# A change to a kernel

A Trainium2 kernel in Tile. Each change is traced through the code before it is run; then its result is given, and at the end why.

## The inputs

From the reference program:

~~~python
D_MODEL = 1024
BATCH = 1
SEQ = 128
DEPTH = 2
DEC_BATCH = 1
DEC_SEQ = 512
PAST_LEN = 256
GRID_W = 64
H_A = 4
DH_A = 64
W_A = H_A * 2 * DH_A
H_B = 8
P_B = 64
G_B = 2
N_B = 64
DI_B = H_B * P_B
CONV_K = 5
CONV_DIM = DI_B + 2 * G_B * N_B
SSD_CHUNK = 128
H_C = 8
DH_C = 64
W_C = H_C * DH_C
NA_KH = 8
NA_KW = 16
N_BRANCH = 3
ROPE_BASE = 10000.0
Q_BLOCK = 128
EPS = 1e-6
IN_SIZES = (W_A, W_A, W_A, W_A,
            DI_B, CONV_DIM, 2 * H_B,
            W_C, W_C, W_C, W_C,
            N_BRANCH * D_MODEL)
IN_COLS = sum(IN_SIZES)
kernel_name = 'hybrid_diffattn_ssd_natten_prefix_step'
_first_inputs = setup_inputs
_narrow_inputs = setup_inputs
~~~

The reference program's inputs, by name, type and shape:

~~~text
x_prompt: float32 [1, 128, 1024]
x_sample: float32 [1, 512, 1024]
cache_diff_k: float32 [1, 2, 256, 4, 128]
cache_diff_v: float32 [1, 2, 256, 4, 128]
cache_na_k: float32 [1, 2, 256, 8, 64]
cache_na_v: float32 [1, 2, 256, 8, 64]
state_ssd: float32 [1, 2, 2, 8, 64, 64]
c: float32 [1, 1024]
c_ctx: float32 [1024]
norm_g: float32 [2, 1024]
w_ada: float32 [2, 1024, 3072]
b_ada: float32 [2, 3072]
w_in: float32 [2, 1024, 8464]
lam_q1: float32 [2, 64]
lam_k1: float32 [2, 64]
lam_q2: float32 [2, 64]
lam_k2: float32 [2, 64]
diff_subln_g: float32 [2, 128]
conv_w: float32 [2, 5, 768]
conv_b: float32 [2, 768]
dt_bias: float32 [2, 2, 8]
a_log: float32 [2, 2, 8]
d_skip: float32 [2, 2, 8]
ssd_norm_g: float32 [2, 512]
na_rpb: float32 [2, 8, 15, 31]
w_br_a: float32 [2, 512, 1024]
w_br_b: float32 [2, 512, 1024]
w_br_c: float32 [2, 512, 1024]
w_out: float32 [2, 1024, 1024]
final_g: float32 [1024]
~~~

## The kernel

This version passes the check below. Parts that the changes do not touch are left out, as marked.

~~~python
from contextlib import ExitStack
from itertools import chain
import math
import numpy as np
import concourse.bass as bass
import concourse.tile as tile
from concourse import mybir
F32 = mybir.dt.float32
F32R = mybir.dt.float32r
AF = mybir.ActivationFunctionType
ALU = mybir.AluOpType
AX = mybir.AxisListType
PSUM = bass.MemoryType.PSUM
DRAM = bass.MemoryType.DRAM
DEPTH = 2
NT = 640
EPS = 1e-6
NEG = -1e30
SWAP = [(i + 16) % 32 for i in range(32)]
CA_Q, CA_K, CA_V, CA_G = 0, 512, 1024, 1536
CB_Z, CB_X, CB_DT = 2048, 2560, 3328
CC_Q, CC_K, CC_V, CC_G = 3344, 3856, 4368, 4880
C_M = 5392
FEAT = [c + 128 * i for c, n in ((CB_X, 6), (CA_K, 4), (CA_Q, 4), (CA_G, 4), (CC_V, 4), (CC_K, 4), (CC_Q, 4), (CC_G, 4), (C_M, 24))
        for i in range(n)]
FEAT_AT = {c: i for i, c in enumerate(FEAT)}
LA = ((), (0, 1), (2, 3), (4, 5, 6, 7))
LC = ((), (0,), (1,), (2, 3, 4, 5, 6, 7))
MA = ((), (0,), (1,), (2, 3))
M_ID, M_TF, M_TB, M_LE, M_GE, M_ONE = range(6)
def host_layout(inp):
    f = np.float32
    a = {}
    A = np.ascontiguousarray
    x = np.concatenate([inp["x_prompt"][0], inp["x_sample"][0]], axis=0)
    a["x"] = A(x.T.reshape(8, 128, NT))
    w = np.asarray(inp["w_in"]).reshape(DEPTH, 8, 128, -1)
# ... lines 38 to 69 left out
    for v in range(3):
        i = [0, 1, 3][v]
        for c16 in range(16):
            col = 16 * i + c16
            s0 = min(max(col - 8, 0), 48)
            for kb in range(4):
                for kc in range(8):
                    k = 8 * first[v][kb] + kc
                    if s0 <= k < s0 + 16:
                        tab[:, c16, :, v, kb, :, kc] = rpb[:, :, :, k - col + 15]
    a["rpb"] = tab
# ... lines 81 to 93 left out
OUTS = {
# ... lines 95 to 101 left out
class Net:
    def __init__(self, nc, tc, a, o, dump=None):
        self.nc, self.tc, self.a, self.o = nc, tc, a, o
        self.dump = dump or (lambda *_: None)
    def pool(self, name, bufs=1, side="right", space=None):
        kw = dict(name=name, bufs=bufs, reuse_waits="tile")
        if space is None:
            kw["side"] = side
        else:
            kw["space"] = space
        return self.tc.tile_pool(**kw)
    def dma(self, out, in_):
        self.nc.sync.dma_start(out=out, in_=in_)
    def weights(self, src, k, n):
        nc = self.nc
        view = lambda t: t[:, 0:k * n].rearrange("p (k n) -> p k n", k=k)
        raw = view(self.wraw.tile([128, 1056], F32, tag="raw", name="raw"))
        self.dma(raw, src)
        hi = view(self.whi.tile([128, 1056], F32R, tag="hi", name="hi"))
        lo = view(self.wlo.tile([128, 1056], F32R, tag="lo", name="lo"))
        nc.scalar.activation(hi, raw, AF.Copy)
        nc.vector.tensor_tensor(out=lo, in0=raw, in1=hi, op=ALU.subtract)
        next(self.side, None)
        return hi, lo
    def w_part(self, l, m, part):
        return self.weights(self.a["w_feat"][l, m, :, 4 * part:4 * part + 4], 4, 128)
    def w_in(self, l, c):
        return self.weights(self.a["w_feat"][l, FEAT_AT[c]], 8, 128)
    def bank(self):
        return self.mm.tile([128, 512], F32, tag="mm", name="mm")
    def feat(self, w, rhs, evac, m=0, halves=(0, 1), part=None):
# ... lines 133 to 135 left out
        K = len(rhs)
        for half in halves:
            ps = self.bank()[:, 0:320]
            for k in range(K):
                wh, wl = (t[:, k, m * 128:(m + 1) * 128] for t in w)
                rh, rl = (t[:, half * 320:(half + 1) * 320] for t in rhs[k])
                for n, (s, r) in enumerate(((wh, rh), (wh, rl), (wl, rh))):
                    nc.tensor.matmul(ps, lhsT=s, rhs=r, start=(k == 0 and n == 0), stop=(k == K - 1 and n == 2))
            evac(half, ps)
    def tok(self, w, t, n):
        nc = self.nc
        ps = self.bank()[:, 0:n]
        for k in range(8):
            hi, lo = w[k // 4]
            th, tl = (x[:, t * 128:(t + 1) * 128] for x in self.h[k])
            wh, wl = hi[:, k % 4, 0:n], lo[:, k % 4, 0:n]
            for q, (s, r) in enumerate(((th, wh), (th, wl), (tl, wh))):
                nc.tensor.matmul(ps, lhsT=s, rhs=r, start=(k == 0 and q == 0), stop=(k == 7 and q == 2))
        return ps
    def rstd(self, pool, ps, scale, n, eps_scale=1.0):
        nc = self.nc
        v = pool.tile([128, n], F32, tag=f"rv{n}", name="rv")
        nc.vector.tensor_scalar(out=v, in0=ps, scalar1=scale, scalar2=EPS, op0=ALU.mult, op1=ALU.add)
        r = pool.tile([128, n], F32, tag=f"rs{n}", name="rs")
        nc.gpsimd.tensor_tensor(out=r, in0=v, in1=self.mhalf[:, 0:n], op=ALU.pow)
        return r
    def diag(self, d, r):
        for t in range(5):
            self.nc.vector.tensor_scalar(out=d[:, t * 128:(t + 1) * 128], in0=self.ident, scalar1=r[:, t:t + 1],
                                         scalar2=None, op0=ALU.mult)
    def colsum(self, ps, sq, n0):
        for t in range(5):
            self.nc.tensor.matmul(ps[:, n0 + t:n0 + t + 1], lhsT=sq[:, t * 128:(t + 1) * 128], rhs=self.ones[:, 0:1],
                                  start=True, stop=True)
    def load(self, names):
        for k in names:
            self.sm[k] = self.const.tile(list(self.a[k].shape), F32, name=k)
            self.dma(self.sm[k], self.a[k])
    def load_first(self):
# ... lines 175 to 181 left out
        self.mhalf = c.tile([128, 8], F32, name="mhalf")
        nc.vector.memset(self.mhalf, -0.5)
        self.sc = c.tile([128, 8, 32], F32, name="sc")
        nc.vector.memset(self.sc, 0.0)
        th = c.tile([128, 8, 2], F32, name="cth")
        nc.scalar.activation(th, cc, AF.Tanh, scale=0.5)
        nc.vector.tensor_scalar(out=th, in0=th, scalar1=0.5, scalar2=0.5, op0=ALU.mult, op1=ALU.add)
        nc.vector.tensor_tensor(out=self.sc[:, :, 0:2], in0=th, in1=cc, op=ALU.mult)
    def load_rest(self):
        nc, c = self.nc, self.const
        self.load(["conv_w", "conv_b", "dt_bias", "a_log", "d_skip", "lam", "subln", "ssd_g", "final_g", "rope"])
        self.rope = self.sm["rope"]
        self.trir = c.tile([128, 2, 128], F32R, name="trir")
        nc.vector.tensor_copy(self.trir, self.masks[:, M_TF:M_TB + 1, :])
    def ada_part(self, src, bias, dst, raws, p, pp):
        nc = self.nc
        ps = pp.tile([128, 512], F32, tag="ada", name="ada")[:, 0:256]
# ... lines 199 to 205 left out
        sb = p.tile([128, 256], F32, tag="asb", name="asb", bufs=1)
        nc.scalar.activation(sb, ps, AF.Copy)
        pt = pp.tile([128, 512], F32, tag="ada", name="adat").rearrange("p (b n) -> p b n", b=4)
        for b in range(2):
            nc.tensor.transpose(pt[:, b, :], sb[:, b * 128:(b + 1) * 128], self.ident)
        nc.vector.tensor_tensor(out=dst.rearrange("p (g b) e -> p b g e", b=2),
                                in0=pt[:, 0:2, :].rearrange("p b (g c) -> p b g c", g=4)[:, :, :, 0:2],
                                in1=bias.rearrange("p (g b) -> p b g", b=2).unsqueeze(3).to_broadcast([128, 2, 4, 2]), op=ALU.add)
    def ada(self, l, out, raws, p, pp):
        nc = self.nc
        for c in range(2):
            t = self.const.tile([128, 2, 4, 2], F32, name=f"ss{l}{c}")
            bias = p.tile([128, 8], F32, tag="ab", name="ab", bufs=1)
            nc.vector.tensor_copy(bias.rearrange("p (s b) -> p s b", s=2),
                                  self.sm["b_ada"][:, l, 0:16].rearrange("p (s c b) -> p s c b", s=2, c=2)[:, :, c])
            yield from self.ada_part(
                lambda k: self.a["w_ada"][l, 0:2, k, :, 512 * c:512 * c + 512].rearrange("s p n -> p s n"), bias,
                t.rearrange("p s b e -> p (s b) e"), raws, p, pp)
            ng = self.sm["norm_g"][:, l, 4 * c:4 * c + 4].unsqueeze(2).to_broadcast([128, 4, 2])
            nc.vector.scalar_tensor_tensor(out=t[:, 1], in0=t[:, 1], scalar=1.0, in1=ng, op0=ALU.add, op1=ALU.mult)
            out.append(t)
    def ada_gate(self, l, out, raws, p, pp):
        g = self.const.tile([128, 8, 2], F32, name=f"gate{l}")
        yield from self.ada_part(lambda k: self.a["w_ada"][l, 2, k].rearrange("p (s n) -> p s n", s=2),
                                 self.sm["b_ada"][:, l, 16:24], g, raws, p, pp)
        self.nc.vector.tensor_scalar(out=g, in0=g, scalar1=0.5, scalar2=None, op0=ALU.mult)
        out.append(g)
    def rms_x(self, x, half, pool, pp):
        nc = self.nc
        h0 = half * 320
        h = slice(h0, h0 + 320)
        acc = pool.tile([128, 320], F32, tag="acc", name="acc", bufs=2)
        nc.scalar.activation(acc, x[0][:, h], AF.Square)
        for k in range(1, 8):
            sq = pool.tile([128, 320], F32, tag="sq", name="sq", bufs=2)
            nc.scalar.activation(sq, x[k][:, h], AF.Square)
            nc.vector.tensor_tensor(out=acc, in0=acc, in1=sq, op=ALU.add)
        at = (0, 128, 192)
        ps = pp.tile([128, 512], F32, tag="ms", name="ms", bufs=1)
        v = pool.tile([128, 3], F32, tag="v", name="v", bufs=2)
        r = pool.tile([128, 3], F32, tag="r", name="r", bufs=2)
        for i, c in enumerate(at):
            nc.tensor.matmul(ps[:, i:i + 1], lhsT=acc[:, c:c + 128], rhs=self.ones[:, 0:1], start=True, stop=True)
        nc.vector.tensor_scalar(out=v, in0=ps[:, 0:3], scalar1=1.0 / 1024, scalar2=EPS, op0=ALU.mult, op1=ALU.add)
        nc.gpsimd.tensor_tensor(out=r, in0=v, in1=self.mhalf[:, 0:3], op=ALU.pow)
        rb = pp.tile([128, 512], F32, tag="rb", name="rb", bufs=2)[:, 0:320]
        d = pool.tile([128, 320], F32, tag="d", name="d", bufs=2)
        for i, c in enumerate(at):
            own = slice(0, 128) if i < 2 else slice(64, 128)
            nc.vector.tensor_scalar(out=d[:, c + own.start:c + 128], in0=self.ident[:, own], scalar1=r[:, i:i + 1], scalar2=None,
                                    op0=ALU.mult)
        nc.tensor.matmul(rb, lhsT=self.ones, rhs=d, start=True, stop=True)
        return rb
    def norm(self, l, x, half, ss, p, pp):
        self.norm_part(l, x, half, ss, self.rms_x(x, half, p, pp), range(8), p)
    def norm_part(self, l, x, half, ss, rb, ks, p):
        nc = self.nc
        h = slice(half * 320, half * 320 + 320)
        for k in ks:
            t = p.tile([128, 320], F32, tag="t", name="t", bufs=4)
            nc.vector.tensor_tensor(out=t, in0=x[k][:, h], in1=rb, op=ALU.mult)
            for e, s in (((0, slice(0, 128)), (1, slice(128, 320))) if half == 0 else ((1, slice(0, 320)),)):
                nc.scalar.activation(t[:, s], t[:, s], AF.Identity, scale=ss[k // 4][:, 1, k % 4, e:e + 1],
                                     bias=ss[k // 4][:, 0, k % 4, e:e + 1])
            hi, lo = self.h[k]
            nc.scalar.activation(hi[:, h], t, AF.Copy)
            nc.vector.tensor_tensor(out=lo[:, h], in0=t, in1=hi[:, h], op=ALU.subtract)
    def gate_in(self, l, c, p):
        nc = self.nc
        th = p.tile([128, NT], F32, tag="gate", name="gate")
        def evac(half, ps):
            t = th[:, half * 320:half * 320 + 320]
            nc.scalar.activation(t, ps, AF.Tanh, scale=0.5)
            nc.vector.scalar_tensor_tensor(out=t, in0=t, scalar=1.0, in1=ps, op0=ALU.add, op1=ALU.mult)
        self.feat(self.w_in(l, c), self.h, evac)
        return th
    def put_y(self, m, y):
        nc = self.nc
        hi, lo = self.y[m]
        nc.scalar.activation(hi, y, AF.Copy)
        nc.vector.tensor_tensor(out=lo, in0=y, in1=hi, op=ALU.subtract)
    def diff_v(self, l, hp, p):
        nc, a, o = self.nc, self.a, self.o
        vh = p.tile([128, 6, 256], F32R, tag="vh", name="vh")
        vl = p.tile([128, 6, 256], F32R, tag="vl", name="vl")
        vx = p.tile([128, 256], F32, tag="vx", name="vx")
        vr = p.tile([128, 2, 256], F32, tag="vr", name="vr")
        self.dma(vr, a["cvd"][l, :, :, hp * 256:(hp + 1) * 256])
        nc.scalar.activation(vh[:, 4:6, :], vr, AF.Copy)
        nc.vector.tensor_tensor(out=vl[:, 4:6, :], in0=vr, in1=vh[:, 4:6, :], op=ALU.subtract)
        w = [self.weights(a["w_v"][l, hp, i], 4, 256) for i in range(2)]
        for t in range(5):
            ps = self.tok(w, t, 256)
            if t == 0:
                nc.scalar.activation(vx, ps, AF.Copy)
                self.dma(o["nvd"][l, :, hp * 256:(hp + 1) * 256], vx)
            else:
                nc.scalar.activation(vh[:, t - 1, :], ps, AF.Copy)
                nc.vector.tensor_tensor(out=vl[:, t - 1, :], in0=ps, in1=vh[:, t - 1, :], op=ALU.subtract)
        return vh, vl, vx
    def diff_prep(self, l, p, cp):
        nc = self.nc
        lam_init = 0.8 - 0.6 * math.exp(-0.3 * l)
        lm = p.tile([128, 8], F32, name="lm")
        lt = p.tile([128, 2, 64], F32, name="lt")
        lv = self.sm["lam"][:, l]
        nc.vector.tensor_tensor(out=lt, in0=lv[:, 0:2], in1=lv[:, 2:4], op=ALU.mult)
        nc.vector.tensor_reduce(out=lm[:, 0:2], in_=lt, axis=AX.X, op=ALU.add)
        nc.scalar.activation(lm[:, 2:4], lm[:, 0:2], AF.Exp)
        nc.vector.tensor_tensor(out=lm[:, 4:5], in0=lm[:, 3:4], in1=lm[:, 2:3], op=ALU.subtract)
        nc.vector.tensor_scalar(out=lm[:, 5:6], in0=lm[:, 4:5], scalar1=-lam_init, scalar2=None, op0=ALU.add)
        sg = cp.tile([128, 1], F32, tag="sg", name="sg")
        nc.vector.tensor_scalar(out=sg, in0=self.sm["subln"][:, l:l + 1], scalar1=0.5 * (1.0 - lam_init), scalar2=None,
                                op0=ALU.mult)
        return lm[:, 5:6], sg
    def lat_part(self, half):
        return (slice(128, 320), slice(0, 192)) if half == 0 else (slice(0, 320), slice(192, 512))
    def rope_in(self, l, c, out, ctx, p):
        nc = self.nc
        def evac(half, ps):
            s, d = self.lat_part(half)
            n = d.stop - d.start
            if half == 0:
                nc.scalar.activation(ctx, ps[:, 0:128], AF.Copy)
            sh = p.tile([128, 320], F32, tag="sh", name="sh", bufs=2)[:, 0:n]
            nc.vector.tensor_tensor(out=out[:, d], in0=ps[:, s], in1=self.rope[:, 0, d], op=ALU.mult)
            nc.vector.stream_shuffle(sh, ps[:, s], mask=SWAP)
            nc.gpsimd.tensor_tensor(out=sh, in0=sh, in1=self.rope[:, 1, d], op=ALU.mult)
            nc.vector.tensor_tensor(out=out[:, d], in0=out[:, d], in1=sh, op=ALU.add)
        self.feat(self.w_in(l, c), self.h, evac)
    def diff_kq(self, l, h, p):
        nc, a, o = self.nc, self.a, self.o
        half = (slice(0, 64), slice(64, 128))
        ks = [p.tile([128, 768], F32R, tag=f"ks{m}", name="ks", bufs=2) for m in range(2)]
        qh = [p.tile([128, 512], F32R, tag=f"qh{m}", name="qh", bufs=2) for m in range(2)]
        ql = [p.tile([128, 512], F32R, tag=f"ql{m}", name="ql", bufs=2) for m in range(2)]
        kx = p.tile([128, 128], F32, tag="kx", name="kx", bufs=2)
        qx = p.tile([128, 128], F32, tag="qx", name="qx", bufs=2)
        kr = p.tile([128, 768], F32, tag="kr", name="kr")
        self.dma(kr[:, 512:768], a["ckd"][l, h])
        self.rope_in(l, CA_K + 128 * h, kr[:, 0:512], kx, p)
        self.dma(o["nkd"][l, h], kx)
        for m in range(2):
            own, other = half[m], half[1 - m]
            nc.scalar.activation(ks[m][own, :], kr[own, :], AF.Copy)
            nc.vector.tensor_tensor(out=ks[m][other, :], in0=kr[own, :], in1=ks[m][own, :], op=ALU.subtract)
        qr = p.tile([128, 512], F32, tag="qr", name="qr")
        self.rope_in(l, CA_Q + 128 * h, qr, qx, p)
        for m in range(2):
            qd = p.tile([128, 512], F32, tag="qd", name="qd", bufs=2)
            self.dma(qd[half[0], :], qr[half[m], :])
            self.dma(qd[half[1], :], qr[half[m], :])
            nc.scalar.activation(qh[m], qd, AF.Copy)
            nc.vector.tensor_tensor(out=ql[m], in0=qd, in1=qh[m], op=ALU.subtract)
        return ks, qh, ql, kx, qx
    def diff_attn(self, l, h, v, kq, nlam, p, cp, ps, pp, after_ctx):
        nc = self.nc
        half = (slice(0, 64), slice(64, 128))
        j = h % 2
        vh, vl, vx = v
        ks, qh, ql, kx, qx = kq
        of = cp.tile([128, NT], F32, tag="of", name="of", bufs=4)
        zz = cp.tile([128, 5, 2], F32, tag="zz", name="zz", bufs=2)
        def soft(s, n, t):
            st = p.tile([128, 4], F32, tag="st", name="st", bufs=3)
            e = [p.tile([128, 768], F32, tag=f"e{m}", name="e", bufs=1)[:, 0:n] for m in range(2)]
            nc.vector.tensor_reduce(out=st[:, 0:2], in_=s, axis=AX.X, op=ALU.max)
            nc.vector.tensor_scalar(out=st[:, 0:2], in0=st[:, 0:2], scalar1=-0.125, scalar2=None, op0=ALU.mult)
            for m in range(2):
                nc.scalar.activation(e[m], s[:, m], AF.Exp, bias=st[:, m:m + 1], scale=0.125, accum_out=zz[:, t, m:m + 1])
            nc.vector.reciprocal(st[:, 2:3], zz[:, t, 1:2])
            nc.vector.tensor_scalar(out=st[:, 3:4], in0=st[:, 2:3], scalar1=zz[:, t, 0:1], scalar2=nlam, op0=ALU.mult,
                                    op1=ALU.mult)
            nc.vector.scalar_tensor_tensor(out=e[0], in0=e[1], scalar=st[:, 3:4], in1=e[0], op0=ALU.mult, op1=ALU.add)
            return e[0]
        def bank3():
            return ps.tile([128, 1536], F32, tag="s", name="s")
        s = bank3().rearrange("p (b n) -> p b n", b=3)[:, 0:2, 0:128]
        for m in range(2):
            nc.tensor.matmul(s[:, m, :], lhsT=qx[half[m], :], rhs=kx[half[m], :], start=True, stop=True)
        e = soft(s, 128, 0)
        pt = pp.tile([128, 4, 128], F32, tag="t", name="t")
        nc.tensor.transpose(pt[:, 0, :], e, self.ident)
        px = p.tile([128, 128], F32, tag="px", name="px")
        nc.scalar.activation(px, pt[:, 0, :], AF.Copy)
        ov = pp.tile([128, 512], F32, tag="o", name="o")
        nc.tensor.matmul(ov[:, 0:128], lhsT=vx[:, j * 128:(j + 1) * 128], rhs=px, start=True, stop=True)
        nc.scalar.activation(of[:, 0:128], ov[:, 0:128], AF.Copy)
        after_ctx()
        for qp in range(2):
            ph = p.tile([128, 6, 256], F32R, tag="ph", name="ph")
            pl = p.tile([128, 6, 256], F32R, tag="pl", name="pl")
            for qi in range(2):
                qt = 2 * qp + qi
                s = bank3()
                for m in range(2):
                    for c0, n in (((0, 512), (512, 256)), ((0, 256), (256, 512)))[m]:
                        for i, q in enumerate((qh[m], ql[m])):
                            nc.tensor.matmul(s[:, m * 768 + c0:m * 768 + c0 + n], lhsT=q[:, qt * 128:(qt + 1) * 128],
                                             rhs=ks[m][:, c0:c0 + n], start=(i == 0), stop=(i == 1))
                e = soft(s.rearrange("p (m n) -> p m n", m=2), 768, 1 + qt)
                for b in range(2):
                    pt = pp.tile([128, 4, 128], F32, tag="t", name="t")
                    for i in range(3):
                        kt = 3 * b + i
                        nc.tensor.transpose(pt[:, i, :], e[:, kt * 128:(kt + 1) * 128], self.ident)
                    dst = (slice(None), slice(3 * b, 3 * b + 3), slice(qi * 128, qi * 128 + 128))
                    nc.scalar.activation(ph[dst], pt[:, 0:3, :], AF.Copy)
                    nc.vector.tensor_tensor(out=pl[dst], in0=pt[:, 0:3, :], in1=ph[dst], op=ALU.subtract)
            ov = pp.tile([128, 512], F32, tag="o", name="o")
            for kt in range(6):
                sv = slice(j * 128, (j + 1) * 128)
                for n, (x, q) in enumerate(((vh, ph), (vh, pl), (vl, ph))):
                    nc.tensor.matmul(ov[:, 0:256], lhsT=x[:, kt, sv], rhs=q[:, kt, :], start=(kt == 0 and n == 0),
                                     stop=(kt == 5 and n == 2))
            nc.scalar.activation(of[:, 128 + qp * 256:384 + qp * 256], ov[:, 0:256], AF.Copy)
        return of, zz
    def diff_norm(self, att, cp, pp):
        nc = self.nc
        of, zz = att
        sq = cp.tile([128, NT], F32, tag="diag", name="sq")
        nc.scalar.activation(sq, of, AF.Square)
        ov = pp.tile([128, 512], F32, tag="o", name="o")
        self.colsum(ov, sq, 0)
        rz = cp.tile([128, 5], F32, tag="rz", name="rz")
        nc.vector.reciprocal(rz, zz[:, :, 0])
        ms = cp.tile([128, 5], F32, tag="ms", name="ms")
# ... lines 433 to 436 left out
        d = cp.tile([128, NT], F32, tag="diag", name="diag")
        self.diag(d, r)
        return d
    def diff_out(self, l, h, att, d, g, sg, pp):
        nc = self.nc
        of, zz = att
        for half in range(2):
            ps = pp.tile([128, 512], F32, tag="o", name="o")[:, 0:320]
            nc.tensor.matmul(ps, lhsT=self.ones, rhs=d[:, half * 320:(half + 1) * 320], start=True, stop=True)
            t = of[:, half * 320:half * 320 + 320]
            nc.vector.scalar_tensor_tensor(out=t, in0=t, scalar=sg, in1=ps, op0=ALU.mult, op1=ALU.mult)
        nc.gpsimd.tensor_tensor(out=of, in0=of, in1=g, op=ALU.mult)
        self.dump(f"ya{l}_{h}", of)
        self.put_y(h, of)
    def ssd(self, l):
        nc, a, o, sm = self.nc, self.a, self.o, self.sm
        with ExitStack() as es:
            p = es.enter_context(self.pool("ssd"))
            pa = es.enter_context(self.pool("ps_a", space=PSUM))
            def bank(tag, bufs=1):
                return pa.tile([128, 512], F32, tag=tag, name=tag, bufs=bufs)
            cw = p.tile([128, 6, 5], F32, name="cw")
            cb = p.tile([128, 6], F32, name="cb")
            nc.vector.tensor_scalar(out=cw, in0=sm["conv_w"][:, l], scalar1=0.5, scalar2=None, op0=ALU.mult)
            nc.vector.tensor_scalar(out=cb, in0=sm["conv_b"][:, l], scalar1=0.5, scalar2=None, op0=ALU.mult)
            gz = p.tile([128, 4], F32, name="gz")
            nc.vector.tensor_scalar(out=gz, in0=sm["ssd_g"][:, l], scalar1=0.5, scalar2=None, op0=ALU.mult)
            ds = p.tile([128, 8], F32, name="ds")
            nc.vector.tensor_tensor(out=ds, in0=sm["d_skip"][:, l, 0:8], in1=sm["d_skip"][:, l, 8:16], op=ALU.add)
            xt = p.tile([128, 5, 512], F32, name="xt")
            bt = p.tile([128, 5, 128], F32, name="bt")
            bf = p.tile([128, NT], F32, name="bf")
            cf = p.tile([128, NT], F32, name="cf")
            sz = p.tile([128, 5, 512], F32, name="sz")
            dt = p.tile([128, 5, 16], F32, name="dt")
            with self.pool("conv") as q:
                pads = [None] * 4
                def xbc(m, half, w):
                    if half == 0:
                        pad = pads[m % 4] = self.stage.tile([128, 648], F32, tag=("th", "ac")[m % 2], name="pad")
                        for s in ((0, 2), (130, 134), (646, 648)):
                            nc.gpsimd.memset(pad[:, s[0]:s[1]], 0.0)
                    pad = pads[m % 4]
                    def evac_sum(half, ps):
                        t = self.pre[m]
                        for s, d in ((((0, 128), (2, 130)), ((128, 320), (134, 326))) if half == 0 else (((0, 320), (326, 646)),)):
                            nc.vector.tensor_tensor(out=pad[:, d[0]:d[1]], in0=ps[:, s[0]:s[1]],
                                                    in1=t[:, 320 * half + s[0]:320 * half + s[1]], op=ALU.add)
                    def evac(half, ps):
                        if half == 0:
                            nc.scalar.activation(pad[:, 2:130], ps[:, 0:128], AF.Copy)
                            nc.scalar.activation(pad[:, 134:326], ps[:, 128:320], AF.Copy)
                        else:
                            nc.scalar.activation(pad[:, 326:646], ps, AF.Copy)
                    if l == 0:
                        self.feat(w, self.h, evac_sum, halves=(half,), part=1)
# ... lines 493 to 498 left out
                for m in range(6):
                    if m < 3:
                        xbc(m, 1, w3[m])
                    else:
                        w = load(m)
                        xbc(m, 0, w)
                        xbc(m, 1, w)
                    pad = pads[m % 4]
                    if m < 4:
                        v = q.tile([128, NT], F32, tag="v", name="v", bufs=2)
                    else:
                        v = (bf, cf)[m - 4]
                    for s0, d0, n in ((0, 0, 128), (132, 128, 512)):
                        nc.vector.tensor_scalar(out=v[:, d0:d0 + n], in0=pad[:, s0:s0 + n], scalar1=cw[:, m, 0:1],
                                                scalar2=cb[:, m:m + 1], op0=ALU.mult, op1=ALU.add)
                        for k in range(1, 5):
                            nc.vector.scalar_tensor_tensor(out=v[:, d0:d0 + n], in0=pad[:, s0 + k:s0 + k + n],
                                                           scalar=cw[:, m, k:k + 1], in1=v[:, d0:d0 + n],
                                                           op0=ALU.mult, op1=ALU.add)
                    th = q.tile([128, NT], F32, tag="cth", name="cth", bufs=2)
                    nc.scalar.activation(th, v, AF.Tanh)
                    nc.vector.scalar_tensor_tensor(out=v, in0=th, scalar=1.0, in1=v, op0=ALU.add, op1=ALU.mult)
                    self.dump(f"u{l}_{m}", v)
                    if m < 5:
# ... lines 523 to 532 left out
            for i in range(2):
                w = [self.weights(a["w_z"][l, i, e], 4, 264) for e in range(2)]
                for t in range(5):
                    ps = self.tok(w, t, 264)
                    d = sz[:, t, i * 256:(i + 1) * 256]
                    nc.scalar.activation(d, ps[:, 0:256], AF.Tanh, scale=0.5)
                    nc.vector.scalar_tensor_tensor(out=d, in0=d, scalar=1.0, in1=ps[:, 0:256], op0=ALU.add, op1=ALU.mult)
                    nc.vector.tensor_tensor(out=dt[:, t, i * 8:(i + 1) * 8], in0=ps[:, 256:264],
                                            in1=sm["dt_bias"][:, l, i * 8:(i + 1) * 8], op=ALU.add)
            ab = p.tile([128, 5, 16], F32, name="ab")
            nc.vector.scalar_tensor_tensor(out=ab, in0=dt, scalar=-1.0, in1=dt, op0=ALU.mult, op1=ALU.max)
            nc.scalar.activation(ab, ab, AF.Exp, scale=-1.0)
            sr = p.tile([128, 5, 16], F32, name="sr")
            nc.vector.tensor_scalar(out=sr, in0=ab, scalar1=2.0, scalar2=None, op0=ALU.add)
            nc.vector.reciprocal(sr, sr)
            nc.vector.tensor_tensor(out=sr, in0=sr, in1=ab, op=ALU.mult)
            s2 = p.tile([128, 5, 16], F32, name="s2")
# ... lines 550 to 557 left out
            aa = p.tile([128, 16], F32, name="aa")
            nc.scalar.activation(aa, sm["a_log"][:, l], AF.Exp)
            la = p.tile([128, 5, 16], F32, name="la")
            nc.vector.scalar_tensor_tensor(out=la, in0=dt, scalar=-1.0, in1=aa.unsqueeze(1).to_broadcast([128, 5, 16]),
                                           op0=ALU.mult, op1=ALU.mult)
            lh = p.tile([128, 5, 16], F32R, name="lh")
            ll = p.tile([128, 5, 16], F32R, name="ll")
            nc.vector.tensor_copy(lh, la)
            nc.vector.tensor_tensor(out=ll, in0=la, in1=lh, op=ALU.subtract)
            dps = bank("t")
            for kind, mask in enumerate((M_TF, M_TB, M_LE, M_GE, M_ONE, M_ONE)):
                d = kind % 2
                nc.tensor.matmul(dps[:, kind * 40:kind * 40 + 40], lhsT=self.masks[:, mask, :],
                                 rhs=la[:, :, d * 8:d * 8 + 8], start=True, stop=True)
            ex = p.tile([128, 6, 5, 8], F32, name="ex")
            nc.scalar.activation(ex.rearrange("p a b c -> p (a b c)"), dps[:, 0:240], AF.Exp)
            wd = p.tile([128, 2, 5, 8], F32, name="wd")
            for d in range(2):
                nc.vector.tensor_tensor(out=wd[:, d], in0=ex[:, d], in1=dt[:, :, d * 8:d * 8 + 8], op=ALU.mult)
            dd = p.tile([128, 2, 5, 4], F32, name="dd")
            nc.vector.tensor_copy(dd[0:64], ex[0:64, 4:6, :, 0:4])
            nc.vector.tensor_copy(dd[64:128], ex[64:128, 4:6, :, 4:8])
            hs = p.tile([128, 4, 2, 256], F32, name="hs")
            self.dma(hs[:, 0, 0, :], a["st"][l, :, 0, :])
            self.dma(hs[:, 3, 1, :], a["st"][l, :, 1, :])
            def states(c, d):
                xw = p.tile([128, 8, 64], F32, tag="xw", name="xw", bufs=2)
                nc.gpsimd.tensor_tensor(out=xw, in0=xt[:, c].rearrange("p (h e) -> p h e", h=8),
                                        in1=wd[:, d, c].unsqueeze(2).to_broadcast([128, 8, 64]), op=ALU.mult)
                s = bank("t")
                for g in range(2):
                    nc.tensor.matmul(s[64 * g:64 * g + 64, 0:256], lhsT=bt[:, c, 64 * g:64 * g + 64],
                                     rhs=xw[:, 4 * g:4 * g + 4].rearrange("p h e -> p (h e)"), start=True, stop=True)
                return s[:, 0:256]
            for d in range(2):
                s = states(0, d)
                so = p.tile([128, 256], F32, tag="so", name="so")
# ... lines 595 to 607 left out
            for c in range(5):
                tk = slice(c * 128, (c + 1) * 128)
                cps = pa.tile([128, 2, 512], F32, tag="w", name="w")
                for g in range(2):
                    nc.tensor.matmul(cps[:, g, 0:128], lhsT=bf[64 * g:64 * g + 64, tk], rhs=cf[64 * g:64 * g + 64, tk],
                                     start=True, stop=True)
                cbf = p.tile([128, 2, 128], F32, tag="cbf", name="cbf")
                cbb = p.tile([128, 2, 128], F32, tag="cbb", name="cbb")
# ... lines 616 to 620 left out
                for g in range(2):
                    sg = bank("g")
                    for d in range(2):
                        for i, src in enumerate((lh, ll)):
                            rh = p.tile([128, 4, 128], F32R, tag=f"rh{i}", name="rh", bufs=2)
# ... lines 626 to 629 left out
                            else:
                                for r in range(4):
                                    nc.scalar.activation(rh[:, r], (le, ge)[d], AF.Copy, scale=lv[:, r:r + 1])
                            nc.tensor.matmul(sg, lhsT=self.trir[:, d, :], rhs=rh.rearrange("p h n -> p (h n)"),
                                             start=(d == 0 and i == 0), stop=(d == 1 and i == 1))
                    ee = p.tile([128, 4, 128], F32, tag="ee", name="ee", bufs=2)
                    nc.scalar.activation(ee.rearrange("p h n -> p (h n)"), sg, AF.Exp)
                    ma = p.tile([128, 4, 128], F32, tag="ma", name="ma", bufs=2)
                    for r in range(4):
                        h = 4 * g + r
                        nc.scalar.activation(ma[:, r], cbf[:, g], AF.Copy, scale=dt[:, c, h:h + 1])
                        nc.vector.scalar_tensor_tensor(out=ma[:, r], in0=cbb[:, g], scalar=dt[:, c, 8 + h:9 + h], in1=ma[:, r],
                                                       op0=ALU.mult, op1=ALU.add)
                    nc.vector.tensor_tensor(out=ma, in0=ma, in1=ee, op=ALU.mult)
                    for r in range(4):
                        h = 4 * g + r
                        nc.tensor.matmul(yd[:, h * 64:h * 64 + 64], lhsT=ma[:, r], rhs=xt[:, c, h * 64:h * 64 + 64],
                                         start=True, stop=True)
                ysb = p.tile([128, 512], F32, tag="ysb", name="ysb")
                y3 = ysb.rearrange("p (h e) -> p h e", h=8)
# ... lines 650 to 652 left out
                if c > 0:
                    yo = pa.tile([128, 2, 512], F32, tag="w", name="w")
                    for g in range(2):
                        nc.tensor.matmul(yo[:, g, :], lhsT=cf[64 * g:64 * g + 64, tk],
                                         rhs=hs[64 * g:64 * g + 64, c - 1].rearrange("p d n -> p (d n)"), start=True, stop=True)
                    for d in range(2):
                        ty = p.tile([128, 2, 4, 64], F32, tag="ty", name="ty")
# ... lines 660 to 665 left out
                st = p.tile([128, 1], F32, tag="yst", name="yst", bufs=2)
                sq = p.tile([128, 512], F32, tag="ty", name="ysq")
# ... lines 668 to 673 left out
                yf = p.tile([128, 4, 128], F32, tag="yf", name="yf")
# ... lines 675 to 681 left out
    def na_vkq(self, l, hp, p, pp, after_v=lambda: None):
        nc, a, o = self.nc, self.a, self.o
        half = (slice(0, 64), slice(64, 128))
        bias = p.tile([128, 2, 3, 256], F32, tag="bias", name="bias", bufs=2)
# ... lines 686 to 688 left out
        def rows(x):
            return slice(0, 3) if x == 0 else slice(3, 8)
        def by_block(dst, ps, x, scale=1.0):
            s, _ = self.lat_part(x)
            src = ps[:, s].rearrange("p (r b c) -> p b r c", b=8, c=8)
            d = dst.rearrange("p (b r c) -> p b r c", r=8, c=8)
            nc.scalar.activation(d[:, 1:8, rows(x)], src[:, 0:7], AF.Copy, scale=scale)
            nc.scalar.activation(d[:, 0, rows(x)], src[:, 7], AF.Copy, scale=scale)
        vx = p.tile([128, 128], F32, tag="vx", name="vx")
        vf = p.tile([128, 512], F32, tag="vf", name="vf")
        def evac_v(x, ps):
            if x == 0:
                nc.scalar.activation(vx, ps[:, 0:128], AF.Copy)
            by_block(vf, ps, x)
# ... lines 703 to 705 left out
        vs = p.tile([128, 6, 2, 2, 64], F32R, tag="vs", name="vs", bufs=2)
        vr = p.tile([128, 2, 2, 64], F32, tag="vr", name="vr")
# ... lines 708 to 710 left out
        pt = pp.tile([128, 4, 2, 64], F32, tag="t", name="t")
# ... lines 712 to 715 left out
        pt = pp.tile([128, 4, 128], F32, tag="t", name="t")
        nc.tensor.transpose(pt[:, 0, :], vx, self.ident)
        vt = p.tile([128, 128], F32, tag="vt", name="vt")
        nc.scalar.activation(vt, pt[:, 0, :], AF.Copy)
        kx = p.tile([128, 128], F32, tag="kx", name="kx")
        kf = p.tile([128, 768], F32, tag="kf", name="kf")
        self.dma(kf[:, 512:768], a["ckn"][l, hp])
        def evac_k(x, ps):
            if x == 0:
                nc.scalar.activation(kx, ps[:, 0:128], AF.Copy)
            by_block(kf[:, 0:512], ps, x)
        self.feat(self.w_in(l, CC_K + 128 * hp), self.h, evac_k)
        self.dma(o["nkn"][l, hp], kx)
        ks = [p.tile([128, 768], F32R, tag=f"ks{j}", name="ks") for j in range(2)]
# ... lines 730 to 733 left out
        qx = p.tile([128, 128], F32, tag="qx", name="qx")
        qf = p.tile([128, 512], F32, tag="qf", name="qf")
        def evac_q(x, ps):
            if x == 0:
                nc.scalar.activation(qx, ps[:, 0:128], AF.Copy, scale=0.125)
            s, _ = self.lat_part(x)
            nc.scalar.activation(qf.rearrange("p (i r c) -> p i r c", i=4, r=8)[:, :, rows(x)],
                                 ps[:, s].rearrange("p (r i c) -> p i r c", i=4, c=16), AF.Copy, scale=0.125)
        self.feat(self.w_in(l, CC_Q + 128 * hp), self.h, evac_q)
        qh, ql = [], []
        for j in range(2):
            qd = p.tile([128, 512], F32, tag="qd", name="qd")
            self.dma(qd[half[0], :], qf[half[j], :])
            self.dma(qd[half[1], :], qf[half[j], :])
            qh.append(p.tile([128, 512], F32R, tag=f"qh{j}", name="qh"))
            ql.append(p.tile([128, 512], F32R, tag=f"ql{j}", name="ql"))
# ... lines 750 to 752 left out
    def na_ctx(self, vkq, y, p, ps, pp):
        nc = self.nc
        half = (slice(0, 64), slice(64, 128))
        bias, vs, vt, kx, ks, qx, qh, ql = vkq
        st = p.tile([128, 8], F32, tag="st", name="st", bufs=3)
        e = p.tile([128, 512], F32, tag="e", name="e", bufs=2)[:, 0:256].rearrange("p (j n) -> p j n", j=2)
        for j in range(2):
            s = ps.tile([128, 512], F32, tag="s", name="s", bufs=2)[:, 0:128]
# ... lines 761 to 766 left out
        pt = pp.tile([128, 4, 128], F32, tag="t", name="t")
        for j in range(2):
            nc.tensor.transpose(pt[:, j, :], e[:, j], self.ident)
        px = p.tile([128, 2, 128], F32, tag="px", name="px")
        nc.scalar.activation(px, pt[:, 0:2, :], AF.Copy)
        ov = pp.tile([128, 512], F32, tag="o", name="o")
# ... lines 773 to 775 left out
    def na_head(self, j, vkq, y, p, ps, pp):
        nc = self.nc
        half = (slice(0, 64), slice(64, 128))
        bias, vs, vt, kx, ks, qx, qh, ql = vkq
        ph = p.tile([128, 4, 4, 128], F32R, tag="ph", name="ph")
        pl = p.tile([128, 4, 4, 128], F32R, tag="pl", name="pl")
        for i in range(4):
            s = ps.tile([128, 512], F32, tag="s", name="s", bufs=2)
# ... lines 784 to 788 left out
            st = p.tile([128, 8], F32, tag="st", name="st", bufs=3)
            e = p.tile([128, 512], F32, tag="e", name="e", bufs=2)
            nc.vector.tensor_tensor_reduce(out=e[:, 0:256], in0=s[:, 0:256], in1=bias[:, j, (0, 1, 1, 2)[i], :],
                                           scale=1.0, scalar=-3e38, op0=ALU.add, op1=ALU.max, accum_out=st[:, 0:1])
            nc.vector.tensor_reduce(out=st[:, 1:2], in_=s[:, 256:512], axis=AX.X, op=ALU.max)
            nc.vector.tensor_scalar(out=st[:, 2:3], in0=st[:, 0:1], scalar1=st[:, 1:2], scalar2=-1.0, op0=ALU.max,
                                    op1=ALU.mult)
            nc.scalar.activation(e[:, 0:256], e[:, 0:256], AF.Exp, bias=st[:, 2:3], accum_out=st[:, 3:4])
            nc.scalar.activation(e[:, 256:512], s[:, 256:512], AF.Exp, bias=st[:, 2:3], accum_out=st[:, 4:5])
            nc.vector.tensor_tensor(out=st[:, 5:6], in0=st[:, 3:4], in1=st[:, 4:5], op=ALU.add)
            nc.vector.reciprocal(st[:, 6:7], st[:, 5:6])
            nc.vector.tensor_scalar(out=e, in0=e, scalar1=st[:, 6:7], scalar2=None, op0=ALU.mult)
            pt = pp.tile([128, 4, 128], F32, tag="t", name="t")
            for t in range(4):
                nc.tensor.transpose(pt[:, t, :], e[:, t * 128:(t + 1) * 128], self.ident)
            nc.scalar.activation(ph[:, i], pt, AF.Copy)
            nc.vector.tensor_tensor(out=pl[:, i], in0=pt, in1=ph[:, i], op=ALU.subtract)
        ov = pp.tile([128, 512], F32, tag="o", name="o")
        def pv(t, out, sel, first=False, last=False):
            lw = vs[:, t, j].rearrange("p x e -> p (x e)")
            for x, q in enumerate((ph, pl)):
                nc.tensor.matmul(out, lhsT=lw, rhs=sel(q), start=(first and x == 0), stop=(last and x == 1))
        pv(4, ov, lambda q: q[:, :, 2, :], first=True)
        pv(5, ov, lambda q: q[:, :, 3, :])
        for t in (1, 2, 3):
            flat = lambda q: q.rearrange("p i s n -> p (i s) n")
            pv(t, ov[:, (t - 1) * 128:(t + 1) * 128], lambda q: flat(q)[:, 4 * t - 3:4 * t + 1:3, :])
        pv(0, ov[:, 0:128], lambda q: q[:, 0, 0, :])
        pv(0, ov[:, 384:512], lambda q: q[:, 3, 1, :], last=True)
        t2 = p.tile([64, 512], F32, tag="t2", name="t2")
        nc.scalar.activation(t2, ov[64:128, :], AF.Copy)
        tiles = lambda v: v.rearrange("p (i r c) -> p i r c", i=4, r=8)
        nc.vector.tensor_tensor(out=y[half[j], 128:640].rearrange("p (r i c) -> p i r c", r=8, i=4), in0=tiles(ov[0:64, :]),
                                in1=tiles(t2), op=ALU.add)
    def na_out(self, l, hp, y, g):
        self.nc.vector.scalar_tensor_tensor(out=y, in0=y, scalar=0.5, in1=g, op0=ALU.mult, op1=ALU.mult)
        self.dump(f"yc{l}_{hp}", y)
    def logit(self, l, b, m):
        nc = self.nc
        th = self.stage.tile([128, NT], F32, tag="th", name="th")
        def evac(half, ps):
            nc.scalar.activation(th[:, half * 320:half * 320 + 320], ps, AF.Tanh, scale=0.5)
        self.feat(self.w_in(l, C_M + 1024 * b + 128 * m), self.h, evac)
        return th
    def merge(self, l, b, m, wb, accd, first=False, mg=None, thd=None):
# ... lines 834 to 836 left out
        else:
            th = self.stage.tile([128, NT], F32, tag="th", name="th")
            self.dma(th, thd[m])
        if not first:
            ac = self.stage.tile([128, NT], F32, tag="ac", name="ac")
            self.dma(ac, accd[m])
        def evac(half, ps):
            s = slice(half * 320, half * 320 + 320)
            nc.vector.scalar_tensor_tensor(out=th[:, s], in0=th[:, s], scalar=1.0, in1=ps, op0=ALU.add, op1=ALU.mult)
        self.feat(wb, self.y, evac, m % 2)
# ... lines 847 to 850 left out
        else:
            self.dump(f"mg{l}_{m}", th)
            hi, lo = mg[m]
            nc.scalar.activation(hi, th, AF.Copy)
            nc.vector.tensor_tensor(out=lo, in0=th, in1=hi, op=ALU.subtract)
    def logits(self, l, b, ms):
        for m in ms:
            self.dma(self.thd[b, m], self.logit(l, b, m))
    def merges(self, l, b, mps, accd, spilled=(), **kw):
        for mp in mps:
            wb = self.weights(self.a["w_br"][l, b, mp], 4, 256)
            for j in range(2):
                m = 2 * mp + j
                self.merge(l, b, m, wb, accd, thd=self.thd[b] if m in spilled else None, **kw)
    def out_proj(self, l, mg, x, gate, half):
        nc, a = self.nc, self.a
        for m in range(8):
            def evac(_, ps):
                for e, s, d in (((0, slice(0, 128), slice(0, 128)), (1, slice(128, 320), slice(128, 320))) if half == 0
                                else ((1, slice(0, 320), slice(320, 640)),)):
                    nc.vector.scalar_tensor_tensor(out=x[m][:, d], in0=ps[:, s], scalar=gate[:, m, e:e + 1], in1=x[m][:, d],
                                                   op0=ALU.mult, op1=ALU.add)
            self.feat(self.weights(a["w_out"][l, m], 8, 128), mg, evac, halves=(half,))
    def build(self):
        nc, tc, a, o = self.nc, self.tc, self.a, self.o
        with ExitStack() as es:
            E = es.enter_context
# ... lines 878 to 885 left out
            dram = E(tc.tile_pool(name="dram", bufs=1, space=DRAM))
            self.h = [tuple(hpool.tile([128, NT], F32R, name=f"h{s}{k}") for s in "hl") for k in range(8)]
            self.y = [tuple(ypool.tile([128, NT], F32R, name=f"y{s}{k}") for s in "hl") for k in range(4)]
            xd = dram.tile([8, 128, NT], F32, name="xd")
            accd = dram.tile([8, 128, NT], F32, name="accd")
            self.thd = dram.tile([3, 8, 128, NT], F32, name="thd")
# ... lines 892 to 897 left out
            with self.pool("x0") as xp, self.pool("aw0", bufs=9) as wp, self.pool("ps_a0", space=PSUM) as pp:
                x = [xp.tile([128, NT], F32, name=f"x{k}") for k in range(8)]
# ... lines 900 to 902 left out
                ada = self.ada(0, nxt, lambda: wp.tile([128, 1024], F32, tag="aw", name="aw"), wp, pp)
# ... lines 904 to 908 left out
                with self.pool("norm") as np_:
# ... lines 910 to 913 left out
                    for m in range(6):
                        t = pre.tile([128, NT], F32, name=f"pre{m}")
# ... lines 916 to 921 left out
                self.load_rest()
            for l in range(DEPTH):
                with ExitStack() as ph:
                    with self.pool("dv") as vp:
                        self.ssd(l)
                        cp = ph.enter_context(self.pool("carry", side="left"))
                        pp = ph.enter_context(self.pool("ps_c", space=PSUM))
                        v = self.diff_v(l, 0, vp)
                        self.logits(l, 1, range(8))
                        with self.pool("diff") as p, self.pool("ps_d", space=PSUM) as ps:
                            nlam, sg = self.diff_prep(l, p, cp)
                            kq = self.diff_kq(l, 0, p)
                            pend = []
                            for h in range(4):
                                att = self.diff_attn(l, h, v, kq, nlam, p, cp, ps, pp, lambda: pend and pend.pop()())
                                if h < 3:
                                    kq = self.diff_kq(l, h + 1, p)
                                if h == 0:
                                    self.merges(l, 1, range(4), accd, first=True, spilled=range(8))
                                g = self.gate_in(l, CA_G + 128 * h, cp)
                                self.logits(l, 0, LA[h])
                                if h == 1:
                                    v = self.diff_v(l, 1, vp)
                                d = self.diff_norm(att, cp, pp)
                                pend.append(lambda h=h, att=att, d=d, g=g: self.diff_out(l, h, att, d, g, sg, pp))
                    with self.pool("na") as p, self.pool("ps_n", space=PSUM) as ps:
                        ys, gate, nxt = [], [], []
                        raws = lambda: self.wraw.tile([128, 1056], F32, tag="raw", name="raw")[:, 0:1024]
# ... lines 950 to 952 left out
                        for hp in range(4):
                            y = cp.tile([128, NT], F32, tag="of", name="y", bufs=4)
# ... lines 955 to 961 left out
                            g = self.gate_in(l, CC_G + 128 * hp, cp)
                            self.logits(l, 2, LC[hp])
                            self.na_out(l, hp, y, g)
                        for hp in range(4):
# ... lines 966 to 968 left out
                with self.pool("tail") as tp, self.pool("ps_x", space=PSUM) as pp:
                    mg = [tuple(tp.tile([128, NT], F32R, name=f"mg{s}{k}") for s in "hl") for k in range(8)]
                    self.merges(l, 2, range(4), accd, mg=mg, spilled=range(8))
                    with self.pool("x") as xp, self.pool("norm") as np_:
                        x = [xp.tile([128, NT], F32, name=f"x{k}") for k in range(8)]
                        for k in range(8):
                            self.dma(x[k], src[k])
                        for half in range(2):
                            h = slice(half * 320, half * 320 + 320)
                            self.out_proj(l, mg, x, gate[0], half)
                            if l + 1 < DEPTH:
# ... lines 980 to 990 left out
def host_outputs(r):
    y = r["y"].reshape(1024, NT).T
    A = np.ascontiguousarray
    nkd = r["nkd"].transpose(0, 3, 1, 2)[None]
    nvd = r["nvd"].reshape(DEPTH, 128, 4, 128)[None]
    nkn = r["nkn"].transpose(0, 3, 1, 2).reshape(1, DEPTH, 128, 8, 64)
    nvn = r["nvn"].transpose(0, 3, 1, 2).reshape(1, DEPTH, 128, 8, 64)
    nst = r["nst"].reshape(DEPTH, 2, 64, 2, 4, 64).transpose(0, 3, 1, 4, 5, 2).reshape(1, DEPTH, 2, 8, 64, 64)
    return tuple(A(v) for v in (y[None, 0:128], y[None, 128:640], nkd, nvd, nkn, nvn, nst))
def kernel(**inputs):
    import concourse.bacc as bacc
    from concourse.bass_utils import run_bass_kernel_spmd
    arrays = host_layout({k: np.asarray(v) for k, v in inputs.items()})
    nc = bacc.Bacc("TRN2", target_bir_lowering=False, num_devices=1)
    a = {k: nc.dram_tensor("in_" + k, v.shape, mybir.dt.from_np(v.dtype), kind="ExternalInput").ap() for k, v in arrays.items()}
    o = {k: nc.dram_tensor("out_" + k, s, F32, kind="ExternalOutput").ap() for k, s in OUTS.items()}
    with tile.TileContext(nc, schedule_with_timeline_sim=True) as tc:
        Net(nc, tc, a, o).build()
    r = run_bass_kernel_spmd(nc, [{"in_" + k: v for k, v in arrays.items()}], core_ids=[0])
    return host_outputs({k: r.results[0]["out_" + k] for k in OUTS})
~~~

## The check

Each version is built for the chip and then run in the instruction-level simulator with its race detector on. The run must end, and the outputs must be finite and agree with the reference within bounds. A version can fail by a data race, a semaphore race, a deadlock, NaN or inf, wrong values, a read of memory that it has not written, or a refusal by the build. The simulator fills memory that was never written with NaN and refuses most reads of bytes that still belong to an earlier tile. Tile gives a tile its slot at its first write; tiles of one tag take their slots in the order in which the code first writes them, while other ready work may be reordered; a deadlock over slots is found when the kernel is built.

## Change 1, to the kernel above

~~~diff
--- before.py
+++ after.py
@@ -24,8 +24,9 @@
 FEAT = [c + 128 * i for c, n in ((CB_X, 6), (CA_K, 4), (CA_Q, 4), (CA_G, 4), (CC_V, 4), (CC_K, 4), (CC_Q, 4), (CC_G, 4), (C_M, 24))
         for i in range(n)]
 FEAT_AT = {c: i for i, c in enumerate(FEAT)}
-LA = ((), (0, 1), (2, 3), (4, 5, 6, 7))
-LC = ((), (0,), (1,), (2, 3, 4, 5, 6, 7))
+L1 = (0,)
+LA = ((), (1, 2), (3, 4), (5, 6, 7))
+LC = ((0,), (1,), (2,), (3, 4, 5, 6, 7))
 MA = ((), (0,), (1,), (2, 3))
 M_ID, M_TF, M_TB, M_LE, M_GE, M_ONE = range(6)
 def host_layout(inp):
@@ -338,7 +339,7 @@
         half = (slice(0, 64), slice(64, 128))
         ks = [p.tile([128, 768], F32R, tag=f"ks{m}", name="ks", bufs=2) for m in range(2)]
         qh = [p.tile([128, 512], F32R, tag=f"qh{m}", name="qh", bufs=2) for m in range(2)]
-        ql = [p.tile([128, 512], F32R, tag=f"ql{m}", name="ql", bufs=2) for m in range(2)]
+        ql = p.tile([128, 512], F32R, tag="ql", name="ql", bufs=2)
         kx = p.tile([128, 128], F32, tag="kx", name="kx", bufs=2)
         qx = p.tile([128, 128], F32, tag="qx", name="qx", bufs=2)
         kr = p.tile([128, 768], F32, tag="kr", name="kr")
@@ -356,7 +357,7 @@
             self.dma(qd[half[0], :], qr[half[m], :])
             self.dma(qd[half[1], :], qr[half[m], :])
             nc.scalar.activation(qh[m], qd, AF.Copy)
-            nc.vector.tensor_tensor(out=ql[m], in0=qd, in1=qh[m], op=ALU.subtract)
+            nc.vector.tensor_tensor(out=ql[half[m], :], in0=qd[half[m], :], in1=qh[m][half[m], :], op=ALU.subtract)
         return ks, qh, ql, kx, qx
     def diff_attn(self, l, h, v, kq, nlam, p, cp, ps, pp, after_ctx):
         nc = self.nc
@@ -398,11 +399,16 @@
             for qi in range(2):
                 qt = 2 * qp + qi
                 s = bank3()
+                qs = slice(qt * 128, (qt + 1) * 128)
                 for m in range(2):
                     for c0, n in (((0, 512), (512, 256)), ((0, 256), (256, 512)))[m]:
-                        for i, q in enumerate((qh[m], ql[m])):
-                            nc.tensor.matmul(s[:, m * 768 + c0:m * 768 + c0 + n], lhsT=q[:, qt * 128:(qt + 1) * 128],
-                                             rhs=ks[m][:, c0:c0 + n], start=(i == 0), stop=(i == 1))
+                        nc.tensor.matmul(s[:, m * 768 + c0:m * 768 + c0 + n], lhsT=qh[m][:, qs], rhs=ks[m][:, c0:c0 + n],
+                                         start=(m, c0) != (1, 0), stop=False)
+                for chunks in ((2, 1), (0, 0), (1, 2)):
+                    for m, c in enumerate(chunks):
+                        last = (m, c) in ((0, 1), (1, 0), (1, 2))
+                        nc.tensor.matmul(s[:, m * 768 + 256 * c:m * 768 + 256 * c + 256], lhsT=ql[half[m], qs],
+                                         rhs=ks[m][half[m], 256 * c:256 * c + 256], start=False, stop=last)
                 e = soft(s.rearrange("p (m n) -> p m n", m=2), 768, 1 + qt)
                 for b in range(2):
                     pt = pp.tile([128, 4, 128], F32, tag="t", name="t")
@@ -509,8 +515,8 @@
                     else:
                         v = (bf, cf)[m - 4]
                     for s0, d0, n in ((0, 0, 128), (132, 128, 512)):
-                        nc.vector.tensor_scalar(out=v[:, d0:d0 + n], in0=pad[:, s0:s0 + n], scalar1=cw[:, m, 0:1],
-                                                scalar2=cb[:, m:m + 1], op0=ALU.mult, op1=ALU.add)
+                        nc.scalar.activation(v[:, d0:d0 + n], pad[:, s0:s0 + n], AF.Identity, scale=cw[:, m, 0:1],
+                                             bias=cb[:, m:m + 1])
                         for k in range(1, 5):
                             nc.vector.scalar_tensor_tensor(out=v[:, d0:d0 + n], in0=pad[:, s0 + k:s0 + k + n],
                                                            scalar=cw[:, m, k:k + 1], in1=v[:, d0:d0 + n],
@@ -928,6 +934,7 @@
                         pp = ph.enter_context(self.pool("ps_c", space=PSUM))
                         v = self.diff_v(l, 0, vp)
                         self.logits(l, 1, range(8))
+                        self.logits(l, 0, L1)
                         with self.pool("diff") as p, self.pool("ps_d", space=PSUM) as ps:
                             nlam, sg = self.diff_prep(l, p, cp)
                             kq = self.diff_kq(l, 0, p)
~~~

### Trace

1. The hunks in order.
- `L1 = (0,)`, with new `LA` and `LC`: these are the logit columns per head; they touch `thd[0]` and `thd[2]`, stage tag `th`, and the weight pools.
- `diff_kq`: `ql` changes from two tiles (tags `ql0`, `ql1`) to one tile, tag `ql`, bufs=2.
- `diff_kq`: the subtraction writes `ql[half[m], :]`, 64 partitions per m.
- `diff_attn`: the score matmuls into `s` (1536 fp32, three banks) are regrouped with new start/stop flags; the low parts use 64-row operands.
- `ssd`: the first convolution tap moves from VectorE `tensor_scalar` to ScalarE `activation` with AF.Identity.
- `build`: `self.logits(l, 0, L1)` is added before the `diff` pool.

2. Is every `thd` slice still written before `merges` loads it? Branch 0 gets 0 from L1, then () at h=0, 1,2 at h=1, 3,4 at h=2, and 5,6,7 at h=3. That is eight values, each once. Branch 2 gets 0; 1; 2; 3 to 7, again eight, each once. `logits` stores to `self.thd[b, m]`, and `merge` reads it with `self.dma(th, thd[m])`. The call sites of branch 0's merges fall in lines left out. All of branch 0's logits are issued no later than before, except that column 4 moves from h=3 to h=2, which is also earlier. Branch 2's columns move earlier or stay. No merge can therefore be overtaken by a later logit.

3. Does the added `logits` call have its inputs and a place? It runs after `self.logits(l, 1, range(8))`, reads `self.h` as those eight do, takes one `th` tile, two `mm` banks in turn, and one weight set. Each `th` is released by its store DMA, which depends on nothing later, so a ninth `th` cannot wait on something behind it. `next(self.side, None)` in `weights` is called once more here. The `None` default tolerates exhaustion. The generator's contents are partly left out. No weight load is lost in total, since both branches keep eight columns.

4. Is the single `ql` filled with the right numbers? For m=0, `qd` holds `qr[0:64]` in both halves, and `qh[0]` is its rounding. The write is `ql[0:64] = qd[0:64] - qh[0][0:64]`. For m=1, `qd` holds `qr[64:128]` twice, and the write is `ql[64:128] = qd[64:128] - qh[1][64:128]`. So half m carries the low part of query map m. For m=1 both SBUF inputs start at partition 64, the same quadrant, so the Vector hazard over differing quadrants does not arise. The two writes cover all 128 partitions and all 512 columns, and the matmuls read only those.

5. Slots of `ql`: one tile per `diff_kq` call, bufs=2. Head 0 takes slot 0 and head 1 slot 1. Head 2 needs slot 0 after `diff_attn(0)` has finished reading; `diff_kq(2)` is coded after `diff_attn(1)`, so the reader is older code. No cycle forms. SBUF use falls by two 2 KiB slots.

6. Does the product still mean the same? `ks[m][own]` is K high and `ks[m][other]` is K low. The `qh[m]` matmul over 128 rows gives qh·kh + qh·kl. The new matmul `lhsT=ql[half[m], qs]`, `rhs=ks[m][half[m], ...]` gives ql·kh, with both operands starting at partition 64m. Only ql·kl is dropped, a product of two rounding residues. The same term is dropped throughout `feat`, whose triples are hh, hl and lh. The effect is second order in the rounding and stays far below the first-order terms that are kept.

7. Now the written bits, by bank. Bank 0 is columns 0 to 511, bank 1 is 512 to 1023, bank 2 is 1024 to 1535. High pass:
- (m=0, c0=0, n=512): columns 0 to 511, bank 0, start True.
- (0, 512, 256): columns 512 to 767, bank 1, start True. This clears the bits of all of bank 1.
- (1, 0, 256): columns 768 to 1023, bank 1, start False.
- (1, 256, 512): columns 1024 to 1535, bank 2, start True.

Does the third one add onto old contents? The Trainium skill's PSUM page states that a first matmul clears the whole 2 KiB bank for the quadrants it writes, and that a later one without the flag overwrites where the bit is clear. All 128 output partitions are written by both, so columns 768 to 1023 are overwritten. Had it used start True, the pending columns 512 to 767 would lose their bits; the False is what the later low pass needs. Matmuls complete in program order, and Tile keeps two TensorE instructions on one bank in queue order, so the clear precedes.

8. Low pass, unrolled:
- (0,2): columns 512 to 767, bank 1, rows 0 to 63.
- (1,1): 768+256=1024 to 1279, bank 2, rows 64 to 127.
- (0,0): 0 to 255, bank 0.
- (1,0): 768 to 1023, bank 1.
- (0,1): 256 to 511, bank 0.
- (1,2): 1280 to 1535, bank 2.

Map 0 has chunks 2, 0, 1 and map 1 has 1, 0, 2, so the 1536 columns are each added once, onto set bits. Stops fall on (0,1) for bank 0, (1,0) for bank 1, (1,2) for bank 2: in each case the bank's last matmul. The stop flag has no effect on the data in any case.

9. Row tiles: can two 64-row matmuls from different tiles write one bank together? The PSUM page calls that a collision which software must prevent. Neighbours use banks 1,2,0,1,0,2, never equal. Bank 0 is written only by rows 0 to 63, and bank 2 only by rows 64 to 127. Bank 1 is shared by the first, (0,2), and the fourth, (1,0). Between them stands (0,0), on the same rows as (0,2), which cannot stream until (0,2) has streamed its 256 columns. (1,0) starts after (0,0), since the Trainium skill's TensorE page gives starts and ends in program order. So (1,0) begins at least one full stream behind (0,2), and their writes do not coincide. The preceding 128-row matmul into bank 2 occupies both row groups, so (1,1) cannot overlap it. After (1,2) the next TensorE users of `s` wait for `soft`. How strictly a detector treats the bank 1 pair is the remaining doubt.

10. The convolution tap: `activation` computes func(scale·in + bias) with `cw[:, m, 0:1]` and `cb[:, m:m + 1]`, both [128,1] fp32, the same form as in `norm_part`. Both are written before the loop. Ranges are 128 columns from 0, then 512 from 132, unchanged. The VectorE taps read `v` afterwards, and Tile supplies the cross-engine wait. For m<4, `v` has two slots, and v(2) waits on consumers of v(0), all older code. Identity is an ordinary function on this engine.

11. Weighing: no certain fault was found. The riskiest new access is the start=False write to columns 768 to 1023 of bank 1, closed by `start=(m, c0) != (1, 0)`, which leaves the clear to (0,512) before it. Next is the row-tile pair in bank 1, kept apart by `((2, 1), (0, 0), (1, 2))`. The forecast is that the version passes, with a PSUM conflict report as the likeliest way to be wrong.

Verdict before the run: it passes the check (chance of passing: 84 in 100).

### Result

The version failed with a data race.

~~~text
PsumBankConflict: PSUM bank conflict (core 0): PE WRITE(s_2933) and the earlier PE WRITE(s_2933) both use PSUM bank 6, partitions 0-31, and nothing orders them: the earlier instruction is PE instruction #1486 and engine PE is only synchronized with PE instructions through #1469. PSUM collision: two Tensor Engine matmuls from different row tiles (stationary operands at SBUF partitions 0 and 64, tiling mode 64x128) write the same PSUM bank quadrant (partitions 0-127 and 0-127) without ordering. The PE array runs different row tiles of one tiling mode concurrently; on trn2 this is NRT error 1004 (PSUM_COLLISION) at 4 or more fp32 columns per matmul and silently wrong sums at 1-2 columns.
Prior Instruction I-2938 :  PE Matmult wait:S[DVE_49]>=384 out=[dt.float32@s_2933_set+512:[[1536, 128], [1, 256]]] in=[dt.float32r@ks_2750_set+512:[[768, 64], [1, 256]], dt.float32r@ql_2754_set:[[512, 64], [1, 128]]] start_tensor_calc=False stop_tensor_calc=False tile_size=(64, 128) tile_position=(0, 0) 
Current Instruction I-2941 :  PE Matmult out=[dt.float32@s_2933_set+768:[[1536, 128], [1, 256]]] in=[dt.float32r@ks_2751_set+49152:[[768, 64], [1, 256]], dt.float32r@ql_2754_set+32768:[[512, 64], [1, 128]]] start_tensor_calc=False stop_tensor_calc=True tile_size=(64, 128) tile_position=(64, 0) 
~~~

## Trying a fix

Both writes are in bank 6, bank 1 of `s_2933`. I-2938 (#1486) is low product (0,2): columns 512 to 767, `ql` and `ks[0]` rows 0 to 63. I-2941 is (1,0): columns 768 to 1023, rows 64 to 127. They are different row tiles of mode 64x128, and PE is synchronized only through #1469. Step 9 took ordered starts and the intervening (0,0) for separation; neither is a semaphore. The change's `ql[half[m], qs]` made both products 64-row. Since 768 columns end mid-bank, reordering chunks cannot help. Bank 1 needs one row tile only. A `kz` tile, zero in rows 0 to 63, lets (1,0) use all 128 rows of packed `ql`, before any 64-row product. Banks 0 and 2 each have one row tile; the context scores use separate banks.

~~~diff
--- before.py
+++ after.py
@@ -351,4 +351,8 @@
             nc.scalar.activation(ks[m][own, :], kr[own, :], AF.Copy)
             nc.vector.tensor_tensor(out=ks[m][other, :], in0=kr[own, :], in1=ks[m][own, :], op=ALU.subtract)
+        kz = p.tile([128, 256], F32R, tag="kz", name="kz", bufs=2)
+        nc.scalar.activation(kz[half[0], :], kr[half[0], 0:256], AF.Copy, scale=0.0)
+        nc.scalar.activation(kz[half[1], :], kr[half[1], 0:256], AF.Copy)
+        ks.append(kz)
         qr = p.tile([128, 512], F32, tag="qr", name="qr")
         self.rope_in(l, CA_Q + 128 * h, qr, qx, p)
@@ -405,9 +409,9 @@
                         nc.tensor.matmul(s[:, m * 768 + c0:m * 768 + c0 + n], lhsT=qh[m][:, qs], rhs=ks[m][:, c0:c0 + n],
                                          start=(m, c0) != (1, 0), stop=False)
-                for chunks in ((2, 1), (0, 0), (1, 2)):
-                    for m, c in enumerate(chunks):
-                        last = (m, c) in ((0, 1), (1, 0), (1, 2))
-                        nc.tensor.matmul(s[:, m * 768 + 256 * c:m * 768 + 256 * c + 256], lhsT=ql[half[m], qs],
-                                         rhs=ks[m][half[m], 256 * c:256 * c + 256], start=False, stop=last)
+                nc.tensor.matmul(s[:, 768:1024], lhsT=ql[:, qs], rhs=ks[2], start=False, stop=False)
+                for m, c in ((0, 2), (1, 1), (0, 0), (1, 2), (0, 1)):
+                    last = (m, c) in ((0, 2), (1, 2), (0, 1))
+                    nc.tensor.matmul(s[:, m * 768 + 256 * c:m * 768 + 256 * c + 256], lhsT=ql[half[m], qs],
+                                     rhs=ks[m][half[m], 256 * c:256 * c + 256], start=False, stop=last)
                 e = soft(s.rearrange("p (m n) -> p m n", m=2), 768, 1 + qt)
                 for b in range(2):
~~~

The 64-row writes now go to banks 1, 2, 0, 2, 0 from row tiles 0, 64, 0, 64, 0, so no bank mixes tiles. All six chunks are still added once. The zero rows cancel map 0's part of `ql`. `kz` takes 2 KiB per partition over two slots, below the 4 KiB that packing `ql` freed. The remaining risks are the zero-scaled copy and a detector rule for 128-row beside 64-row writes; the reported run accepted that order. Chance of passing: 85 in 100.

The patched version passed the check.

The run confirms that the bank conflict is gone and that the outputs agree; the patched version was not run on a chip. The patch cures the fault: (1,0) now uses 128 rows, so no bank gets two row tiles. "Bank 1 needs one row tile only" is too strong, since a wait between the two products would also serve. One of six low products stops being 64-row, and `kz` takes back 2 of the 4 KiB saved.

## Why change 1 failed

The deciding rule is on the Trainium skill's PSUM page: different row tiles must not write one bank at the same time, and software must order them. Before the change every head's low score product used all 128 rows, so one row tile served the shared bank. On a chip, overlapping writes would collide (error 1004), but whether this pair overlaps with two matmuls between has not been run.

The trace in hindsight. Step 9 went wrong. It found the exact pair in bank 1 and closed it with "(1,0) begins at least one full stream behind (0,2), and their writes do not coincide." Program order of starts and ends is not the synchronisation that the PSUM page asks of software for different row tiles. Tile does not supply it either: these two TensorE accesses to one bank of one `s` tile get queue order only. Step 7 relied on that queue order without the exception for row tiles, harmless there because its matmuls are 128-row.

The printed code hinted at the rule. The context scores use `qx[half[m]]` with one bank per map through `b=3`, and `cps` and `yo` give each `g` its own 512 columns.

Step 2's "except that column 4" is also off: columns 0 and 2 move earlier too. Nothing follows from it. The columns and flags in steps 7 and 8 recount correctly, and the patched version keeps the high pass of step 7.

To carry over. When a change splits matmuls into row tiles (operands starting at partitions 0 and 64), list the PSUM bank and the 32-partition quadrants of each output, and require that no bank and quadrant gets two row tiles of one tiling mode without a wait for the earlier matmul or an explicit drain between them. Queue order does not count as that wait, and neither did the two 64-row matmuls that stood between this pair.
